# A change to a kernel

A Trainium2 kernel in raw Bass. Each change is traced through the code before it is run; then its result is given, and at the end why.

## The inputs

From the reference program:

~~~python
D_MODEL = 1024
BATCH = 1
SEQ = 256
DEPTH = 2
D_FF = 2816
EPS = 1e-6
NSA_HEADS = 8
NSA_KV_GROUPS = 2
HEAD_DIM = 64
NSA_WIDTH = NSA_HEADS * HEAD_DIM
KV_WIDTH = NSA_KV_GROUPS * HEAD_DIM
CMP_BLOCK = 32
CMP_STRIDE = 16
CMP_HIDDEN = 128
SLC_BLOCK = 64
RATIO = SLC_BLOCK // CMP_STRIDE
SLC_TOP_N = 16
WINDOW = 512
Q_BLOCK = 128
FORCE_BONUS = 1e4
CONV_WIDTH = 512
CONV_K = 3
IN_SIZES = (NSA_WIDTH, 3 * NSA_HEADS, KV_WIDTH, KV_WIDTH, KV_WIDTH, KV_WIDTH,
            KV_WIDTH, KV_WIDTH, CONV_WIDTH, CONV_WIDTH, CONV_WIDTH)
IN_COLS = sum(IN_SIZES)
IN_SPLITS = tuple(int(s) for s in np.cumsum(IN_SIZES)[:-1])
MIX_OUT = NSA_WIDTH + CONV_WIDTH
RWKV_HEAD = 64
RWKV_HEADS = D_MODEL // RWKV_HEAD
DECAY_LORA = 64
AAA_LORA = 64
GATE_LORA = 128
LNX_EPS = 64e-5
DEPTH_2 = 1
MEM_LEN = 256
SSD_HEADS = 16
SSD_HEAD_DIM = 64
SSD_INNER = SSD_HEADS * SSD_HEAD_DIM
SSD_GROUPS = 4
SSD_STATE = 128
SSD_CONV = 4
SSD_CHUNK = 128
ATT_HEADS = 16
ATT_HEAD_DIM = 64
KV_RANK = 256
def setup_inputs(seed=0):
    out = dict(first_inputs(seed))
    for name, value in second_inputs(seed + 1).items():
        if name != "x":
            out[name + "_2"] = value
    for name, value in third_inputs(seed + 2).items():
        if name != "x":
            out[name + "_3"] = value
    return out
def setup_inputs(seed=0):
    import zlib
    import numpy as np
    out = dict(_drawn_inputs(seed))
    spreads = {}
    factors = {'gla_b_gate_3': 3.42, 'gla_norm_3': 35.028, 'kv_norm_3': 23.006, 'swa_sinks_3': 64.0}
    for name, (base, spread) in spreads.items():
        noise = np.random.default_rng([zlib.crc32(name.encode()), seed]).standard_normal(out[name].shape)
        drawn = base * np.exp(spread * noise) if base else spread * noise
        out[name] = __import__('jax').numpy.asarray(drawn.astype(out[name].dtype))
    for name, factor in factors.items():
        out[name] = (out[name] * factor).astype(out[name].dtype)
    return out
~~~

## The kernel

This version passes the check below. Parts that the changes do not touch are left out, as marked.

~~~python
import itertools
from contextlib import ExitStack
import numpy as np
import concourse.bass as bass
from concourse import mybir
P = 128
D = 1024
FF = 2816
NF = FF // P
T1 = 256
T3 = 272
NPAR = 2
# ... lines 13 to 17 left out
ALPHA = 2.0 ** 0.25
# ... lines 19 to 25 left out
    at, out = 0, {}
# ... lines 27 to 46 left out
        at, n = CSTS[name]
# ... lines 48 to 79 left out
    at = np.concatenate([np.arange(16, T3), np.arange(16)]).astype(np.float32)
    ang = at[None, :] * freq[:, None].astype(np.float32)
    cos, sin, turn = np.ones((P, T3), np.float32), np.zeros((P, T3), np.float32), np.zeros((P, P), np.float32)
# ... lines 83 to 107 left out
class Line:
    def __init__(self, e, own):
        self.e, self.own, self.n, self.top = e, own, 0, {}
    def wait_ge(self, h, v):
        if self.top.get(id(h), 0) < v:
            self.top[id(h)] = v
            self.e.wait_ge(h, v)
    def mark(self, inst):
        inst.then_inc(self.own, 1)
        self.n += 1
    def turn(self):
        self.wait_ge(self.own, self.n)
    def tt(self, o, a, b, op):
        return self.e.tensor_tensor(o, a, b, op)
    def ts(self, o, a, s1, s2, op0, op1=None):
        if s2 is None:
            return self.e.tensor_scalar(o, a, s1, None, op0)
        return self.e.tensor_scalar(o, a, s1, s2, op0, op1)
    def stt(self, o, a, s, b, op0, op1):
        return self.e.scalar_tensor_tensor(o, a, s, b, op0, op1)
# ... lines 128 to 131 left out
    def act(self, o, a, f, **kw):
        return self.e.activation(o, a, f, **kw)
    def mm(self, o, a, b, first=True, final=True, loose=False):
        return self.e.matmul(o, a, b, start=first, stop=final, skip_group_check=loose)
    def mm3(self, o, a, b, first=True, final=True, loose=False):
# ... lines 137 to 143 left out
class Weights:
    def __init__(self, K):
        self.K, self.units = K, []
        self.raw, at = K.place("raw", NRAW * UNIT)
# ... lines 148 to 150 left out
        self.cvh, self.cvl, self.cvp, self.done = [K.sem(n) for n in ("cvh", "cvl", "cvp", "wdone")]
        self.at_act = self.at_dve = self.at_pool = self.nring = 0
        self.his, self.before, self.last = [], [], {}
    def add(self, *aps, spare=None, at=()):
        first, at = len(self.units), list(at)
        for i, ap in enumerate(aps):
            w, key = first + i, self.nring % NHI
            if i in at:
                key = id(spare), at.index(i) % len(spare)
                self.his.append(spare[key[1]])
            else:
                self.his.append(self.hi_[:, key * UNIT:(key + 1) * UNIT])
                self.nring += 1
            self.before.append(self.last.get(key))
            self.last[key] = w
            self.units.append(ap)
        return first
# ... lines 168 to 170 left out
    def col(self, w, k):
        return [x[:, k * P:(k + 1) * P] for x in self.views(w)]
# ... lines 173 to 178 left out
    def hi(self, act, upto):
        for w in range(self.at_act, min(upto, len(self.units))):
            act.wait_ge(self.landed[w % NRAW], 16 * (w // NRAW + 1))
            if self.before[w] is not None:
                act.wait_ge(*self.used(self.before[w]))
            r = w % NRAW * UNIT
            act.act(self.views(w)[0], self.raw[:, r:r + UNIT], ACT.Copy).then_inc(self.cvh, 1)
            self.at_act = w + 1
# ... lines 187 to 189 left out
        hi, lo = self.views(w)
        return e.tt(lo, self.raw[:, r:r + UNIT], hi.bitcast(F32), ALU.subtract)
    def lo(self, dve, upto):
        for w in range(self.at_dve, min(upto, len(self.units))):
            if w % 3 != 2:
                self.low(dve, w).then_inc(self.cvl, 1)
            self.at_dve = w + 1
    def lo_pool(self, pool, upto):
        for w in range(self.at_pool, min(upto, len(self.units))):
            if w % 3 == 2:
                self.low(pool, w).then_inc(self.cvp, 1)
            self.at_pool = w + 1
# ... lines 202 to 208 left out
class K:
    def __init__(self, nc, ctx, d, out):
# ... lines 211 to 213 left out
        self.at = (nc.sbuf_base + 63) // 64 * 64
        self.W = Weights(self)
# ... lines 216 to 218 left out
        self.xT = p3(self.place("xT", 8 * T3)[0][:, :], 8)
        h, at = self.place("hT_hi", 8 * T3)
        self.Hf, self.H = p3(h[:, :], 8), p3(self.alias("hh", at, 8 * T3)[:, :], 8)
        l, at = self.place("hT_lo", 8 * T3)
        self.Lf, self.L = p3(l[:, :], 8), p3(self.alias("hl", at, 8 * T3)[:, :], 8)
        self.HL = (self.H, self.L)
        self.yT = p3(self.place("yT", 8 * T3)[0][:, :], 8)
        self.sq_, at = self.place("sq", 8 * T3)
        self.sq, self.sqR = p3(self.sq_[:, :], 8), p3(self.alias("sqr", at, 8 * T3)[:, :], 8)
        self.rstd = p3(self.place("rstd", 3 * T3)[0][:, :], 3)
        self.tmp = p3(self.place("tmp", 4 * T3)[0][:, :], 4)
        self.small, _ = self.place("small", 464)
        self.NA = (nc.sbuf_usable_end - self.at) // 4 // 16 * 16
        self.A, self.Aat = self.place("arena", self.NA)
        self.banks = ctx.enter_context(nc.psum_tensor("ps", [P, 8, 512], F32))
        self.ps = [self.banks[:, i, :] for i in range(8)]
        self.ident, self.ones = self.c("ident"), self.c("ones")
    def place(self, name, n, dt=F32):
        at = self.at
        self.at += (4 * n + 63) // 64 * 64
        return self.nc.alloc_sbuf_tensor_at(name, [P, n], dt, offset=at), at
    def alias(self, name, at, n, dt=F32R):
# ... lines 241 to 258 left out
    def sig(self, name, n):
        b = self.count.get(name, 0)
        self.count[name] = b + n
        return Sig(self.sem(name), b, n)
# ... lines 263 to 269 left out
    def c(self, name, j=None, w=128):
        at, n = CSTS[name]
        if j is None:
            return self.cst[:, at:at + n]
        return self.cst[:, at + j * w:at + (j + 1) * w]
    def col(self, name, j):
        at = COLS[name][0] + j
        return self.cols[:, at:at + 1]
    def row(self, name):
        at, n = ROWS[name]
# ... lines 280 to 282 left out
class Enter:
    def __init__(self, K):
        self.K = K
# ... lines 286 to 289 left out
        K, W = self.K, self.K.W
# ... lines 291 to 306 left out
    def tables(self, pool):
        K, late = self.K, self.asked
# ... lines 309 to 312 left out
        pool.e.dma_start(K.rows[:, :], K.d["rows"].broadcast_to([P, NROW])).then_inc(self.c2, 16)
    def have(self, e):
        e.wait_ge(self.c2, 32)
    def x(self, k):
        return self.xl[k // 2], 16
    def upd_act(self, act, k):
        pass
# ... lines 320 to 323 left out
class Store:
    def __init__(self, K, prev):
        self.K, self.prev, self.ol = K, prev, K.sem("out")
    def pe(self, pe):
        pass
    def act(self, act):
        for k in range(8):
            self.prev.upd_act(act, k)
# ... lines 332 to 336 left out
    def sp(self, sp):
        for k in range(8):
            sp.wait_ge(*self.prev.x(k))
            sp.e.dma_start(self.K.out[k], self.K.xT[:, k, 0:T1]).then_inc(self.ol, 16)
        sp.wait_ge(self.ol, 128)
class Norm:
    def __init__(self, K, T, mult, add, bank, sq=None):
        self.K, self.T, self.mult, self.add, self.bank = K, T, mult, add, bank
        self.sq = K.sq if sq is None else sq
        self.sum, self.var, self.rs, self.spr = [K.sig(n, 1) for n in ("nsum", "nvar", "nrs", "nspr")]
# ... lines 347 to 349 left out
    def sums(self, pe, parts, first=True, final=True):
        K, ps = self.K, self.K.ps[self.bank]
        last = len(parts) - 1
        for i, (k, ready) in enumerate(parts):
            pe.wait_ge(*ready)
            for m, c, n in tiles(self.T):
                t = pe.mm(ps[0:n, m:m + 1], self.sq[:, k, c:c + n], K.ones[:, 0:1], first and i == 0 and m == 0,
                          final and i == last, True)
        if final:
            t.then_inc(self.sum.h, 1)
    def variance(self, dve, over=None, then=None):
        ps = self.K.ps[self.bank]
        dve.wait_ge(*self.sum(0))
        for n, a, b in self.parts:
            r, p = self.r[0:n, a:b], ps[0:n, a:b]
            if over is None:
                t = dve.ts(r, p, self.mult, self.add, ALU.mult, ALU.add)
            else:
                dve.turn()
                t = dve.stt(r, p, self.mult, over[0:n, a:b], ALU.mult, ALU.add)
        t.then_inc(self.var.h, 1)
        if then is not None:
            for n, a, b in self.parts:
                dve.mark(dve.ts(then[0][0:n, a:b], ps[0:n, a:b], self.mult * then[1], self.add * then[1], ALU.mult, ALU.add))
    def power(self, pool):
        half = self.K.c("half")
        pool.wait_ge(*self.var(0))
        for n, a, b in self.parts:
            t = pool.tt(self.r[0:n, a:b], self.r[0:n, a:b], half[0:n, :].broadcast_to([n, b - a]), ALU.pow)
        t.then_inc(self.rs.h, 1)
    def spread(self, pe):
        K = self.K
        pe.wait_ge(*self.rs(0))
        for m, c, n in tiles(self.T):
            t = pe.mm(self.out[:, c:c + n], self.r[0:n, m:m + 1].broadcast_to([n, P]), K.ident[0:n, 0:n])
        t.then_inc(self.spr.h, 1)
class RmsExit:
    BANK = 6
    def __init__(self, K, T, down, gain, j, half, over=None, sq=None):
        self.K, self.T, self.down, self.over = K, T, down, over
        self.sq = K.sq if sq is None else sq
        self.gain = lambda k: K.col(gain, j * 8 + k)
        f = 4.0 if half else 1.0
        self.norm = Norm(K, T, f / D, f * 1e-6, self.BANK, self.sq)
        self.y, self.ysq, self.pr, self.xu = [K.sig(*a) for a in (("y", 8), ("ysq", 8), ("pair", 3), ("xu", 8))]
        down.early = self.early
    def early(self, pe, n):
        if n == 6:
            pe.wait_ge(*self.y(0))
            self.norm.sums(pe, [(0, self.pr(0))], True, False)
        if n == 7:
            self.norm.sums(pe, [(2, self.pr(1))], False, False)
# ... lines 402 to 404 left out
    def act(self, act):
        K, T = self.K, self.T
        for n in range(8):
            act.wait_ge(*self.down.bank(n))
            act.act(self.sq[:, n, 0:T], self.down.ps(n)[:, 0:T], ACT.Square).then_inc(self.ysq.h, 1)
            if n in (1, 4):
                self.K.W.hi(act, self.down.upto(4 + n // 4))
    def dve(self, dve):
        K, T = self.K, self.T
        for n in range(8):
            if n == 6:
                self.norm.variance(dve, self.over)
            dve.wait_ge(*self.ysq(n))
            dve.cp(K.yT[:, n, 0:T], self.down.ps(n)[:, 0:T]).then_inc(self.y.h, 1)
            if n in (1, 3, 5):
                k = n - 1
                dve.tt(self.sq[:, k, 0:T], self.sq[:, k, 0:T], self.sq[:, k + 1, 0:T], ALU.add).then_inc(self.pr.h, 1)
            if n in (2, 4):
                self.K.W.lo(dve, self.down.upto(3 + n // 2))
    def pool(self, pool):
        self.K.W.lo_pool(pool, self.down.upto(5))
        self.norm.power(pool)
    def x(self, k):
        return self.xu(k)
    def upd_act(self, act, k):
        pass
    def upd_dve(self, dve, k):
        K, T = self.K, self.T
        dve.wait_ge(*self.norm.spr(0))
        x, y = K.xT[:, k, 0:T], K.yT[:, k, 0:T]
        dve.mark(dve.stt(y, y, self.gain(k), self.norm.out, ALU.mult, ALU.mult))
        dve.turn()
        dve.tt(x, x, y, ALU.add).then_inc(self.xu.h, 1)
    def upd_pool(self, pool):
        pass
# ... lines 440 to 503 stand in the diff
    def __init__(self, K, T, prev, gain, j, kept=True, led=False, bank=4):
        self.K, self.T, self.prev, self.led = K, T, prev, led
        self.lead = None
        self.gain = lambda k: K.col(gain, j * 8 + k)
        self.hh, self.hl, self.sq, self.pr = [K.sig(*a) for a in (("hh", 8), ("hl", 8), ("sq", 8), ("pair", 4))]
        if kept:
            self.rs = K.sig("rstd", 1)
        self.norm = Norm(K, T, 1.0 / D, 1e-6, bank)
        self.start = isinstance(prev, Enter)
        self.var, self.after = K.small[:, 0:3], 4e-6
    def act(self, act):
        K, T = self.K, self.T
        if self.start:
            act.wait_ge(*K.enter.gains())
            for k in range(8):
                self.high(act, k)
            K.W.hi(act, 4)
            K.enter.all(act)
            for k in range(8):
                self.square(act, k)
            return
        self.prev.upd_act(act, 0)
        for k in range(8):
            if k < 7:
                self.prev.upd_act(act, k + 1)
            self.high(act, k)
            self.square(act, k)
    def high(self, act, k):
        act.wait_ge(*self.prev.x(k))
        act.act(self.K.H[:, k, 0:self.T], self.K.xT[:, k, 0:self.T], ACT.Copy, scale=self.gain(k)).then_inc(self.hh.h, 1)
    def square(self, act, k):
        act.act(self.K.sq[:, k, 0:self.T], self.K.xT[:, k, 0:self.T], ACT.Square).then_inc(self.sq.h, 1)
    def dve(self, dve):
        K, T = self.K, self.T
# ... lines 538 to 540 left out
        for k in range(8):
# ... lines 542 to 544 left out
            dve.wait_ge(*self.hh(k))
# ... lines 546 to 551 left out
    def low(self, dve, k):
        K, T = self.K, self.T
        dve.stt(K.L[:, k, 0:T], K.xT[:, k, 0:T], self.gain(k), K.H[:, k, 0:T].bitcast(F32),
                ALU.mult, ALU.subtract).then_inc(self.hl.h, 1)
    def variance(self, dve):
        K, T = self.K, self.T
        for k in (0, 2, 4, 6):
            dve.wait_ge(*self.sq(k + 1))
            dve.tt(K.sq[:, k, 0:T], K.sq[:, k, 0:T], K.sq[:, k + 1, 0:T], ALU.add).then_inc(self.pr.h, 1)
        self.norm.variance(dve, then=(self.var, self.after))
    def pool(self, pool):
        self.prev.upd_pool(pool)
    def scale(self, act):
        act.wait_ge(*self.norm.spr(0))
        act.act(self.K.rstd[:, 2, 0:self.T], self.norm.out, ACT.Copy).then_inc(self.rs.h, 1)
    def root(self, pool):
        self.norm.power(pool)
class Again(Lazy):
    def __init__(self, K, T, lead, gain, j):
        self.K, self.T, self.prev, self.lead = K, T, lead, lead
        self.gain = lambda k: K.col(gain, j * 8 + k)
        self.hh, self.hl, self.rs = [K.sig(*a) for a in (("hh", 8), ("hl", 8), ("rstd", 1))]
        self.norm, self.start = lead.entry.norm, False
    def act(self, act):
        for k in range(8):
            act.wait_ge(*self.lead.done(k))
            self.high(act, k)
        self.lead.empty(act)
    def dve(self, dve):
        for k in range(8):
            dve.wait_ge(*self.hh(k))
            self.low(dve, k)
        self.lead.entry.variance(dve)
    def pool(self, pool):
        pass
    def root(self, pool):
        self.lead.turned(pool, self.rs)
class Split:
# ... lines 590 to 597 stand in the diff
                self.prev.upd_act(act, k + 1)
            act.wait_ge(*self.prev.x(k))
            act.act(K.H[:, k, 0:T], K.xT[:, k, 0:T], ACT.Copy).then_inc(self.hh.h, 1)
    def dve(self, dve):
        K, T = self.K, self.T
        self.prev.upd_dve(dve, 0)
# ... lines 604 to 613 stand in the diff
    def __init__(self, K, T, prev, gain, j=0, parts=True):
        self.K, self.T, self.prev, self.parts = K, T, prev, parts
        self.gain = lambda k: K.col(gain, j * 8 + k)
        self.sq, self.wh = K.sig("sq", 8), K.sig("whole", 8)
        if parts:
            self.hh, self.hl = K.sig("hh", 8), K.sig("hl", 8)
        self.norm = Norm(K, T, 1.0 / D, 1e-6, 4)
    def pe(self, pe):
        self.norm.sums(pe, [(k, self.sq(k)) for k in range(8)])
        self.norm.spread(pe)
    def act(self, act):
        K, T = self.K, self.T
        for k in range(8):
            self.prev.upd_act(act, k)
            act.wait_ge(*self.prev.x(k))
            act.act(K.sq[:, k, 0:T], K.xT[:, k, 0:T], ACT.Square).then_inc(self.sq.h, 1)
        for k in range(8 * self.parts):
            act.wait_ge(*self.wh(k))
            act.act(K.H[:, k, 0:T], K.sq[:, k, 0:T], ACT.Copy).then_inc(self.hh.h, 1)
    def dve(self, dve):
        K, T = self.K, self.T
# ... lines 635 to 637 left out
        dve.wait_ge(*self.norm.spr(0))
        for k in range(9):
# ... lines 640 to 643 left out
            if k and self.parts:
                dve.wait_ge(*self.hh(k - 1))
                dve.tt(K.L[:, k - 1, 0:T], K.sq[:, k - 1, 0:T], K.H[:, k - 1, 0:T].bitcast(F32),
                       ALU.subtract).then_inc(self.hl.h, 1)
# ... lines 648 to 650 left out
class Down:
    BANKS = (6, 7, 0, 1, 2, 3, 4, 5)
    def __init__(self, K, T, name, src, nk, ready, free=None, spare=()):
        self.K, self.T, self.src, self.nk, self.ready, self.free = K, T, src, nk, ready, free
        self.u = K.W.add(*[K.d[name][j] for j in range(nk)], spare=spare, at=range(nk - len(spare), nk))
        self.after = self.u + nk
# ... lines 657 to 659 left out
        self.early = None
    def upto(self, n):
        return min(self.after + n, self.reach)
    def ps(self, n):
        return self.K.ps[self.BANKS[n]]
    def bank(self, n):
        return self.fin(n) if n < 7 else self.K.W.used(self.u + self.nk - 1)
    def pe(self, pe):
        K, T, nk = self.K, self.T, self.nk
        ends = nk > 8
        groups = [range(3)] * ends + [(k,) for k in range(3 * ends, nk - 3)] + [range(nk - 3, nk)]
        for ks in groups:
            for n in range(8):
# ... lines 673 to 676 left out
                for k in ks:
                    K.W.need(pe, self.u + k)
                    pe.wait_ge(*self.ready(k))
                    w = [x[:, n * P:(n + 1) * P] for x in K.W.views(self.u + k)]
                    t = pe.mm3(self.ps(n)[:, 0:T], w, [x[:, k, 0:T] for x in self.src], k == 0, k == nk - 1)
                    if n == 7:
                        t.then_inc(K.W.done, 1)
                    elif k == nk - 1:
                        t.then_inc(self.fin.h, 1)
    def act(self, act):
        for k in range(self.nk - 3):
            self.K.W.hi(act, min(self.u + k + self.ahead, self.upto(3)))
# ... lines 689 to 694 left out
class Ffn:
    def __init__(self, K, T, wg, wu, wd, entry, exit_):
        self.K, self.T, self.entry = K, T, entry
# ... lines 698 to 703 left out
        self.down = Down(K, T, wd, K.hf, NF, self.hfl, lambda n: self.mul(NF - 4 + n // 2), K.spare)
        self.exit = exit_(self.down)
        self.next = len(K.W.units)
    def pair(self, j):
        i = j if j < 2 else (j + 1) % 4
        return self.K.ps[2 * i], self.K.ps[2 * i + 1]
    def unit(self, pe, u, ps):
        K, T = self.K, self.T
# ... lines 712 to 714 left out
        t.then_inc(K.W.done, 1)
    def pe(self, pe):
        K, T = self.K, self.T
        lead = self.lead
        start = lead or self.lazy and self.entry.start
        for i, k in itertools.product(range(4), range(8)) if start else [(i, k) for k in range(8) for i in range(4)]:
            pe.wait_ge(*self.entry.hl(k))
            K.W.need(pe, self.u + i)
            t = pe.mm3(K.ps[i][:, 0:T], K.W.col(self.u + i, k), [x[:, k, 0:T] for x in K.HL], k == 0, k == 7)
            if k == 7:
                t.then_inc(K.W.done, 1)
# ... lines 726 to 731 left out
        for j in range(2, NF):
# ... lines 733 to 736 left out
            if j == 2 and self.lazy:
                if lead:
                    pe.wait_ge(*self.entry.rs(0))
# ... lines 740 to 748 left out
    def act(self, act):
        K, T, W, u = self.K, self.T, self.K.W, self.u
        self.entry.act(act)
        W.hi(act, u + 8)
        if self.lazy:
            self.entry.scale(act)
        for j in range(NF):
            tmp = K.tmp[:, j % 4, 0:T]
            if j == 4 and self.lead:
                self.lead.kept(act)
            if self.lazy:
                act.wait_ge(*self.gsc(j))
                act.act(tmp, tmp, ACT.Silu).then_inc(self.sl.h, 1)
            else:
                act.wait_ge(*W.used(u + 2 * j))
                if j > 3:
                    act.wait_ge(*self.hfl(j - 4))
                act.act(tmp, self.pair(j)[0][:, 0:T], ACT.Silu).then_inc(self.sl.h, 1)
            W.hi(act, u + max(2 * j + 6, 8))
            act.wait_ge(*self.mul(j))
            act.act(K.hf[0][:, j, 0:T], tmp, ACT.Copy).then_inc(self.hfh.h, 1)
            W.hi(act, u + max(2 * j + 7, 9))
        self.down.act(act)
        self.exit.act(act)
        W.hi(act, self.next + 5)
    def dve(self, dve):
        K, T, W, u = self.K, self.T, self.K.W, self.u
        self.entry.dve(dve)
        W.lo(dve, u + 8)
        if self.lazy:
            dve.wait_ge(*self.entry.rs(0))
# ... lines 780 to 799 left out
        K, W, u = self.K, self.K.W, self.u
# ... lines 801 to 821 left out
class Param:
    def __init__(self, K, slot, *loads):
        self.K, self.slot, self.loads = K, slot, loads
        self.name = f"par{slot}"
        K.count[self.name] = K.count.get(self.name, 0) + 16 * len(loads)
        self.v = K.count[self.name]
    def view(self, i=0):
        off, w, p0, p1, _ = self.loads[i]
# ... lines 830 to 835 left out
class Mixer:
    def lin(self, pe, u, ps, src, T, ready=None):
        W = self.K.W
# ... lines 839 to 844 left out
    def first(self, pe, u, banks, src, T, ready):
        W = self.K.W
# ... lines 847 to 853 left out
class Nsa(Mixer):
    def __init__(self, K, entry, exit_):
        K.begin()
        self.K, self.entry = K, entry
# ... lines 858 to 871 left out
        self.S = buf(16 * T1, 8, 2, T1)
# ... lines 873 to 886 left out
        self.sc, self.mx, self.ex, self.pr, self.tr, self.pta, self.pv, self.oh, self.ol = [
            K.sig(n, 8) for n in ("scores", "rowmax", "exps", "probs", "turned", "pta", "pv", "oh", "ol")]
        self.down = Down(K, T1, "nsa_out", self.mix, 8, lambda k: self.ol(4 + k) if k < 4 else self.chl(k - 4), spare=spare)
# ... lines 890 to 893 left out
    def bank(self, j):
        return self.K.ps[j % 4]
    def pe(self, pe):
        K, W, ps, ev = self.K, self.K.W, self.K.ps, self.ev
# ... lines 898 to 946 left out
        K = self.K
# ... lines 948 to 956 left out
        K, m, u = self.K, w // 4, w % 4
# ... lines 958 to 972 left out
        K = self.K
# ... lines 974 to 992 left out
    def turn(self, pe, w):
        K, m, u = self.K, w // 4, w % 4
        pe.wait_ge(*self.pr(w))
        if w:
            pe.wait_ge(*self.pta(w - 1))
        else:
            pe.wait_ge(*self.fc(3))
        for r in range(2):
            h, b = 2 * u + r, K.ps[5 + r]
            for x in range(2):
                for c in range(m + 1):
                    at = (x * (m + 1) + c) * P
                    t = pe.tr(b[:, at:at + P], self.S[:, h, x, c * P:(c + 1) * P], K.ident)
        t.then_inc(self.tr.h, 1)
    def values(self, pe, w):
        K, m, u = self.K, w // 4, w % 4
# ... lines 1009 to 1024 left out
        K, W, ps, ev = self.K, self.K.W, self.K.ps, self.ev
# ... lines 1026 to 1096 left out
        K, W, ps, ev = self.K, self.K.W, self.K.ps, self.ev
# ... lines 1098 to 1143 left out
        K = self.K
# ... lines 1145 to 1152 left out
        K = self.K
# ... lines 1154 to 1162 left out
        K, z, t = self.K, self.z, self.K.tmp[:, c, 0:T1]
# ... lines 1164 to 1181 left out
        K = self.K
# ... lines 1183 to 1209 left out
        K, m, u = self.K, w // 4, w % 4
# ... lines 1211 to 1242 left out
        W = self.K.W
# ... lines 1244 to 1256 left out
class Rwkv(Mixer):
    C0 = float(np.exp(np.float64(-0.5)))
    EVERY, HOPS, NB, NS = 5, 23, 8, 5
    def __init__(self, K, entry, exit_):
        K.begin()
        self.K, self.entry = K, entry
# ... lines 1263 to 1272 left out
        W = 12288
# ... lines 1274 to 1278 left out
        hf, lf, y, sq, tmp = [flat(v) for v in (K.Hf, K.Lf, K.yT, K.sq, K.tmp)]
# ... lines 1280 to 1283 left out
        self.T = [s[:, 1536:2048].rearrange("p (i x c) -> p i x c", i=2, x=4) for s in slots]
# ... lines 1285 to 1295 left out
        self.var = [s[:, 96 + 8 * i:100 + 8 * i] for i in range(2)]
        sg = K.own
        self.xx, self.xt, self.hh, self.hl, self.xl = [
            sg(*a) for a in (("xx", 8), ("xmt", 24), ("xmh", 24), ("xml", 24), ("xlora", 3))]
# ... lines 1300 to 1316 left out
        self.down = Down(K, T1, "l1_w_o", K.HL, 8, lambda q: self.tl(q // 2), spare=spare)
# ... lines 1318 to 1346 left out
        K, W = self.K, self.K.W
# ... lines 1348 to 1365 left out
        K, ps = self.K, self.K.ps
# ... lines 1367 to 1400 left out
    def pe_hop(self, pe, i, s):
        K, ps = self.K, self.K.ps
        m, hg, cs = self.at(i)
        sl, ln = i % self.NS, i % 2
# ... lines 1405 to 1448 left out
        elif s < 14:
            lv, half = (s - 4) // 2, (s - 4) % 2
# ... lines 1451 to 1538 left out
    def upto(self, n):
        return self.u + 5 + (3 * n // 5 if n < 16 else n - 6 if n < 19 else 13 + (n - 19) // 2)
# ... lines 1541 to 1585 left out
    def act_hop(self, act, i, s):
        K, ps, C0 = self.K, self.K.ps, self.C0
        ln, sl = i % 2, i % self.NS
# ... lines 1589 to 1719 left out
    def dve_hop(self, dve, i, s):
        K, ps = self.K, self.K.ps
        m, hg, cs = self.at(i)
        ln, sl = i % 2, i % self.NS
# ... lines 1724 to 1756 left out
        elif s < 14:
            lv, half = (s - 4) // 2, (s - 4) % 2
# ... lines 1759 to 1786 left out
        elif s == 20:
            var = self.var[ln]
# ... lines 1789 to 1792 left out
        elif s == 21:
            y = self.reg(self.r, i).rearrange("p (h j) -> p h j", j=64)
            dve.wait_ge(*self.yw(i))
            dve.tt(y, y, bc(self.var[ln], 64), ALU.mult).then_inc(self.y1.h, 1)
        elif s == 22 and m:
            dve.wait_ge(*self.th(hg))
            dve.tt(K.L[:, 2 * hg:2 * hg + 2, 0:T1], self.Sb(i, 0)[:, :].rearrange("p (q t) -> p q t", q=2),
                   K.H[:, 2 * hg:2 * hg + 2, 0:T1].bitcast(F32), ALU.subtract).then_inc(self.tl.h, 1)
    def centre(self, dve, i):
# ... lines 1802 to 1811 left out
        t.then_inc(self.y0.h, 1)
# ... lines 1813 to 1834 left out
    def pool_hop(self, pool, i, s):
        K = self.K
        m, hg, cs = self.at(i)
        ln, sl = i % 2, i % self.NS
# ... lines 1839 to 1864 left out
        elif s == 20:
# ... lines 1866 to 1873 left out
            var = self.var[ln]
            pool.tt(var, var, K.c("half").broadcast_to([P, 4]), ALU.pow).then_inc(self.yw.h, 1)
# ... lines 1876 to 1884 left out
class Hybrid(Mixer):
    def __init__(self, K, entry, exit_):
# ... lines 1887 to 1945 left out
        self.s1, self.mx, self.ex, self.pr, self.tr, self.pta, self.pv, self.oh, self.ol = [
            K.sig(x, n) for x in ("scores", "rowmax", "exps", "probs", "turned", "pta", "pv", "oh", "ol")]
# ... lines 1948 to 1954 left out
    GATT = (5, 6, 7, 3, 4, 0, 1, 2)
    EARLY, LATE = 3, (0, 2, 4, 6, 8)
    def bank(self, j):
        return self.K.ps[j % 4 if j < 16 else j % 2]
    def gbank(self, x):
        return self.K.ps[6 if x == 1 else 7]
    def pe(self, pe):
        K, W, ps, ev = self.K, self.K.W, self.K.ps, self.ev
        self.first(pe, self.u, ps[0:4], K.HL, T1, self.entry.hl)
        tw, kw = [p3(self.pt.view(i), 8) for i in range(2)]
        pe.wait_ge(*self.pt.have())
        for m in range(2):
            for k in range(8):
                t = pe.mm(ps[6][:, 32 * m:32 * m + 32], K.xT[:, k, m * P:(m + 1) * P], tw[:, k, :], k == 0, k == 7)
        t.then_inc(self.tk.h, 1)
        for k in range(8):
            t = pe.mm(ps[7][0:64, 0:T1], kw[:, k, :], K.xT[:, k, 0:T1], k == 0, k == 7)
        t.then_inc(self.kx.h, 1)
        for j in range(4, 42):
            pe.wait_ge(*ev(j - (4 if j < 16 else 2)))
            self.lin(pe, self.u + j, self.bank(j), K.HL, T1)
            if j == 8:
# ... lines 1977 to 1997 left out
        pe.wait_ge(*self.yn(7))
# ... lines 1999 to 2070 left out
    def group(self, pe, n):
        m, gr = n // 4, n % 4
        tc = slice(m * P, (m + 1) * P)
        G, L, _ = self.gbanks(n)
# ... lines 2075 to 2176 left out
    def turn(self, pe, w):
        K, m, u = self.K, w // 8, w % 8
        pe.wait_ge(*self.pr(w))
        if w > 1:
            pe.wait_ge(*self.pta(w - 2))
        else:
            pe.wait_ge(*self.uve(w))
        for r in range(2):
            for c in range(m + 1):
                at = (r * (m + 1) + c) * P
                t = pe.tr(K.ps[4 + w % 2][:, at:at + P], self.S[:, w % 4, r, c * P:(c + 1) * P], K.ident)
        t.then_inc(self.tr.h, 1)
# ... lines 2189 to 2335 left out
    def dve(self, dve):
# ... lines 2337 to 2453 left out
        for k in range(9):
# ... lines 2455 to 2462 left out
            if k:
                dve.wait_ge(*self.ma(k - 1))
                dve.wait_ge(*self.mh(k - 1))
                dve.tt(self.mp[1][:, k - 1, :], self.merged[:, k - 1, :], self.mp[0][:, k - 1, :].bitcast(F32),
                       ALU.subtract).then_inc(self.ml.h, 1)
# ... lines 2468 to 2479 left out
    def decays(self, dve):
        dve.wait_ge(*self.t0(0))
        dve.wait_ge(*self.sp1(0))
        dve.stt(self.dt, self.dt, 0.0, self.scr, ALU.max, ALU.add).then_inc(self.sp2.h, 1)
# ... lines 2484 to 2488 left out
    def conv(self, dve, j):
# ... lines 2490 to 2498 left out
        dve.stt(v, u[:, 0:T1], wc[0], v, ALU.mult, ALU.add).then_inc(self.cv.h, 1)
    def decay(self, dve, n):
        K, m, gr = self.K, n // 4, n % 4
        G, L, _ = self.gbanks(n)
# ... lines 2503 to 2551 left out
    def rowmax(self, dve, w):
# ... lines 2553 to 2567 left out
        dve.ts(mx, mx, -1.0, None, ALU.mult).then_inc(self.mx.h, 1)
    def probs(self, dve, w):
# ... lines 2570 to 2577 left out
        t.then_inc(self.pr.h, 1)
    def pool(self, pool):
# ... lines 2580 to 2586 left out
        for j in range(42):
# ... lines 2588 to 2594 left out
            if j == 34:
                pool.wait_ge(*self.yv(0))
                pool.tt(self.nr, self.nr, K.c("half").broadcast_to([P, 8]), ALU.pow).then_inc(self.yw.h, 1)
# ... lines 2598 to 2608 left out
class Mem(Mixer):
    def __init__(self, K, entry, exit_):
# ... lines 2611 to 2618 left out
        self.mT = [K.over("mT" + "hl"[i], 13312 + 2048 * i, 8, T1) for i in range(2)]
# ... lines 2620 to 2623 left out
        self.st = [(K.small[:, 8 * w:8 * w + 1], K.small[:, 8 * w + 1:8 * w + 2]) for w in range(8)]
        self.mh, self.ml = K.sig("me_hi", 4), K.sig("me_lo", 4)
        self.ev = Evacs(K, "A" * 16)
        self.vf, self.ve, self.va = sg("me_v", 3), sg("me_vd", 2), sg("me_va", 2)
        self.sc, self.mx, self.ex, self.pr, self.tr, self.pta, self.pv, self.oh, self.ol = [
            K.sig(x, 8) for x in ("scores", "rowmax", "exps", "probs", "turned", "pta", "pv", "oh", "ol")]
        self.down = Down(K, T1, "w_mo", K.HL, 8, lambda k: self.ol(k // 2 * 2 + 1), spare=spare)
        self.exit = exit_(self.down)
        self.next = len(K.W.units)
    def bank(self, j):
        return self.K.ps[2 + j % 4 if j < 8 else j % 2]
# ... lines 2635 to 2651 stand in the diff
                self.scores(pe, j - 9)
                self.scores(pe, j - 8)
        for k in range(8):
            w = self.u + 16 + k
            W.need(pe, w)
            hi, lo = W.views(w)
            for m in range(2):
                for h in range(2):
                    t = pe.mm3(ps[4 + 2 * m + h][:, :], [x[:, k, m * P:(m + 1) * P] for x in self.mT],
# ... lines 2661 to 2663 left out
            t.then_inc(W.done, 1)
# ... lines 2665 to 2682 left out
    def turn(self, pe, w):
        pe.wait_ge(*self.pr(w))
        if w > 1:
            pe.wait_ge(*self.pta(w - 2))
        for c in range(2):
            t = pe.tr(self.K.ps[w % 2][:, c * P:(c + 1) * P], self.S[:, w, c * P:(c + 1) * P], self.K.ident)
        t.then_inc(self.tr.h, 1)
# ... lines 2690 to 2699 left out
    def act(self, act):
# ... lines 2701 to 2703 left out
        for j in range(17):
# ... lines 2705 to 2715 left out
            if j > 9 and j % 2 == 0:
                for w in (j - 10, j - 9):
                    mx, den = self.st[w]
                    act.wait_ge(*self.mx(w))
                    act.act(self.S[:, w, :], ps[2 + w % 2][:, 0:T1], ACT.Exp, bias=mx, accum_out=den).then_inc(self.ex.h, 1)
# ... lines 2721 to 2735 left out
    def dve(self, dve):
# ... lines 2737 to 2758 left out
        for w in range(8):
# ... lines 2760 to 2762 left out
            dve.tt(K.L[:, 2 * h:2 * h + 2, c], ps[w % 4][:, 0:T1].rearrange("p (i t) -> p i t", i=2),
                   K.H[:, 2 * h:2 * h + 2, c].bitcast(F32), ALU.subtract).then_inc(self.ol.h, 1)
# ... lines 2765 to 2772 left out
    def early_dve(self, dve):
        mem = p3(self.pm.view(), 8)
        dve.wait_ge(*self.pm.have())
        for q in range(0, 8, 2):
            dve.wait_ge(*self.mh(q // 2))
            dve.tt(self.mT[1][:, q:q + 2, :], mem[:, q:q + 2, :], self.mT[0][:, q:q + 2, :].bitcast(F32),
                   ALU.subtract).then_inc(self.ml.h, 1)
    def rowmax(self, dve, w):
# ... lines 2781 to 2784 left out
        dve.ts(mx, mx, -1.0, None, ALU.mult).then_inc(self.mx.h, 1)
    def probs(self, dve, w):
# ... lines 2787 to 2791 left out
        dve.ts(s, s, den, None, ALU.mult).then_inc(self.pr.h, 1)
# ... lines 2793 to 2805 left out
class Enter3:
# ... lines 2807 to 2818 left out
    def act(self, act):
        pass
# ... lines 2821 to 2827 left out
    def x(self, k):
        return self.prev.x(k)
    def upd_act(self, act, k):
        self.prev.upd_act(act, k)
        if k == 0:
            act.wait_ge(*self.mc(0))
# ... lines 2834 to 2840 left out
class Gla(Mixer):
# ... lines 2842 to 2964 left out
    def sums(self, pe, h):
        K = self.K
        pe.wait_ge(*self.oq(h))
        pe.wait_ge(*(self.ov(h - 1) if h else self.ac(3)))
        for i in range(2):
            for m, c, n in TILES:
                t = pe.mm(K.ps[2][0:n, 384 + m:385 + m], self.o2[:, i, c:c + n], K.ones[:, 0:1],
                          i == 0 and m == 0, i == 1, True)
        t.then_inc(self.osm.h, 1)
    def spread(self, pe, h):
        K = self.K
        pe.wait_ge(*self.orr(h))
        if h:
            pe.wait_ge(*self.osc(h - 1))
        for m, c, n in TILES:
            t = pe.mm(K.ps[3][:, c:c + n], self.r[h][0:n, m:m + 1].broadcast_to([n, P]), K.ident[0:n, 0:n])
        t.then_inc(self.osp.h, 1)
# ... lines 2982 to 3133 left out
    def variance(self, dve, h):
        dve.wait_ge(*self.osm(h))
        for n, a, b in ((P, 0, 2), (16, 2, 3)):
            t = dve.ts(self.r[h][0:n, a:b], self.K.ps[2][0:n, 384 + a:384 + b], 1.0 / 256, 1e-6, ALU.mult, ALU.add)
        t.then_inc(self.ov.h, 1)
# ... lines 3139 to 3151 left out
    def pool(self, pool):
# ... lines 3153 to 3157 left out
        for j in range(24):
            W.lo_pool(pool, self.u + j + 6)
            if j in self.SUM:
                h = self.SUM.index(j)
                r, half = self.r[h], K.c("half")
# ... lines 3163 to 3191 left out
class Shared(Mixer):
# ... lines 3193 to 3206 left out
    def done(self, k):
# ... lines 3208 to 3240 left out
    def act(self, act):
        self.entry.act(act)
# ... lines 3243 to 3285 left out
    def x(self, k):
        return self.entry.prev.x(k)
    def upd_act(self, act, k):
        pass
# ... lines 3290 to 3408 left out
    def turn(self, pe, w):
        b = self.K.ps[4]
        pe.wait_ge(*self.pr(w))
        if w:
            pe.wait_ge(*self.pta(w - 1))
        else:
            pe.wait_ge(*self.tb(0))
        for r in range(2):
            pe.tr(b[:, r * P:(r + 1) * P], self.row(w)[:, 176 * r:176 * r + P], self.K.ident)
        t = pe.tr(b[0:48, 256:384], self.row(w)[:, P:176], self.K.ident)
        t.then_inc(self.tr.h, 1)
# ... lines 3420 to 3788 left out
~~~

## The check

Each version is built for the chip and then run in the instruction-level simulator with its race detector on. The run must end, and the outputs must be finite and agree with the reference within bounds. A version can fail by a data race, a semaphore race, a deadlock, NaN or inf, wrong values, a read of memory that it has not written, or a refusal by the build. The simulator fills memory that was never written with NaN and refuses most reads of bytes that still belong to an earlier tile.

## Change 1, to the kernel above

~~~diff
--- before.py
+++ after.py
@@ -440,64 +440,116 @@
 class LayerExit:
     def __init__(self, K, T, down, n, half):
         self.K, self.T, self.down, self.n = K, T, down, n
-        self.f = 2.0 if half else 1.0
-        self.norm = Norm(K, T, 1.0 / D, self.f * self.f * 1e-5, 6)
-        self.y, self.mn, self.yc, self.ysq, self.pr = [
-            K.sig(*a) for a in (("y", 8), ("mean", 1), ("yc", 8), ("ysq", 8), ("pair", 3))]
+        self.f = 1.0 / (ALPHA * (2.0 if half else 1.0))
+        self.y, self.mn, self.yc, self.ysq = [K.sig(*a) for a in (("y0", 1), ("mean", 1), ("yc", 8), ("ysq", 8))]
+        self.sum, self.off, self.var, self.rs, self.spo, self.spr = [
+            K.sig(s, 1) for s in ("lsum", "loff", "lvar", "lrs", "lspo", "lspr")]
         self.yn, self.xa = K.sig("yn", 8), K.sig("xa", 8)
-        self.mean = down.ps(2)
-    def means(self, pe):
-        K, T = self.K, self.T
-        pe.wait_ge(*self.y(2))
-        for k in range(8):
-            pe.wait_ge(*self.y(k))
-            t = pe.mm(self.mean[:, 0:T], K.ones, K.yT[:, k, 0:T], k == 0, k == 7)
-        t.then_inc(self.mn.h, 1)
-    def squares(self):
-        return [(2 * i, self.pr(i)) for i in range(3)] + [(k, self.ysq(k)) for k in (6, 7)]
+        self.r, self.nd, self.v, self.q = [K.small[:, at:at + 2] for at in (300, 304, 308, 312)]
+        self.first, self.sums, self.ob, self.rb = [down.ps(i) for i in (0, 1, 0, 1)]
+        down.early = self.early
+    def bias(self, k):
+        return self.K.col(f"ln{self.n}_b_2", k)
+    def early(self, pe, n):
+        if n == 2:
+            pe.wait_ge(*self.y(0))
+            pe.mm(self.first[:, 0:self.T], self.K.ones, self.K.yT[:, 0, 0:self.T]).then_inc(self.mn.h, 1)
+        if n == 4:
+            pe.wait_ge(*self.yc(1))
+            self.add(pe, 0)
+        if n > 3:
+            self.add(pe, n - 3)
+    def add(self, pe, k):
+        K = self.K
+        pe.wait_ge(*self.yc(k))
+        if k:
+            for m in range(2):
+                pe.mm(self.sums[:, 4 + m:5 + m], K.yT[:, k, m * P:(m + 1) * P], K.ones[:, 0:1], False, k == 7, True)
+        pe.wait_ge(*self.ysq(k))
+        for m in range(2):
+            t = pe.mm(self.sums[:, m:m + 1], K.sq[:, k, m * P:(m + 1) * P], K.ones[:, 0:1], k == 0 and m == 0, k == 7, True)
+        if k == 7:
+            t.then_inc(self.sum.h, 1)
+    def tail(self, pe):
+        for k in (5, 6, 7):
+            self.add(pe, k)
+    def spread(self, pe, of, ready, to, done):
+        pe.wait_ge(*ready(0))
+        for m in range(2):
+            t = pe.mm(to[:, m * P:(m + 1) * P], of[:, m:m + 1].broadcast_to([P, P]), self.K.ident)
+        t.then_inc(done.h, 1)
+    def offset(self, pe):
+        self.spread(pe, self.nd, self.off, self.ob, self.spo)
+    def root(self, pe):
+        self.spread(pe, self.r, self.rs, self.rb, self.spr)
     def pe(self, pe):
-        self.means(pe)
-        self.norm.sums(pe, self.squares())
-        self.norm.spread(pe)
+        self.tail(pe)
+        self.offset(pe)
+        self.root(pe)
     def act(self, act):
         K, T = self.K, self.T
-        K.W.hi(act, self.down.upto(5))
+        K.W.hi(act, self.down.upto(4))
         for k in range(8):
             act.wait_ge(*self.yc(k))
             act.act(K.sq[:, k, 0:T], K.yT[:, k, 0:T], ACT.Square).then_inc(self.ysq.h, 1)
+            if k == 3:
+                K.W.hi(act, self.down.upto(5))
     def dve(self, dve):
         K, T = self.K, self.T
-        for n in range(8):
-            dve.wait_ge(*self.down.bank(n))
-            dve.stt(K.yT[:, n, 0:T], K.xT[:, n, 0:T], ALPHA * self.f, self.down.ps(n)[:, 0:T],
-                    ALU.mult, ALU.add).then_inc(self.y.h, 1)
-            if n in (2, 4):
-                K.W.lo(dve, self.down.upto(3 + n // 2))
+        y = lambda k: K.yT[:, k, 0:T]
+        x = lambda k: K.xT[:, k, 0:T]
+        c = self.first[:, 0:T]
+        dve.wait_ge(*self.down.bank(0))
+        dve.stt(y(0), self.down.ps(0)[:, 0:T], self.f, x(0), ALU.mult, ALU.add).then_inc(self.y.h, 1)
+        K.W.lo(dve, self.down.upto(4))
         dve.wait_ge(*self.mn(0))
-        dve.wait_ge(*self.y(7))
-        for k in range(8):
-            y = K.yT[:, k, 0:T]
-            dve.stt(y, self.mean[:, 0:T], -1.0 / D, y, ALU.mult, ALU.add).then_inc(self.yc.h, 1)
-            if k in (3, 5, 7):
-                i = k - 3
-                dve.wait_ge(*self.ysq(i + 1))
-                dve.tt(K.sq[:, i, 0:T], K.sq[:, i, 0:T], K.sq[:, i + 1, 0:T], ALU.add).then_inc(self.pr.h, 1)
-        self.norm.variance(dve)
+        dve.wait_ge(*self.y(0))
+        dve.stt(y(0), c, -1.0 / P, y(0), ALU.mult, ALU.add).then_inc(self.yc.h, 1)
+        dve.mark(dve.stt(y(1), c, -1.0 / P, x(1), ALU.mult, ALU.add))
+        for k in range(1, 8):
+            if k < 7:
+                dve.mark(dve.stt(y(k + 1), c, -1.0 / P, x(k + 1), ALU.mult, ALU.add))
+            dve.wait_ge(*self.down.bank(k))
+            dve.turn()
+            dve.stt(y(k), self.down.ps(k)[:, 0:T], self.f, y(k), ALU.mult, ALU.add).then_inc(self.yc.h, 1)
+            if k == 4:
+                K.W.lo(dve, self.down.upto(5))
+        dve.wait_ge(*self.sum(0))
+        dve.ts(self.nd, self.sums[:, 4:6], -1.0 / D, None, ALU.mult).then_inc(self.off.h, 1)
+        dve.wait_ge(*self.off(0))
+        dve.mark(dve.tt(self.q, self.nd, self.nd, ALU.mult))
+        dve.turn()
+        dve.mark(dve.stt(self.v, self.sums[:, 0:2], 1.0 / D, self.q, ALU.mult, ALU.subtract))
+        dve.turn()
+        dve.ts(self.v, self.v, 0.0, 1e-5 / ALPHA ** 2, ALU.max, ALU.add).then_inc(self.var.h, 1)
+        dve.wait_ge(*self.spo(0))
+        dve.wait_ge(*self.yc(7))
+        for k in range(self.AHEAD):
+            self.centred(dve, k)
+    AHEAD = 3
+    def centred(self, dve, k):
+        y = self.K.yT[:, k, 0:self.T]
+        dve.wait_ge(*self.ysq(k))
+        dve.mark(dve.tt(y, y, self.ob[:, 0:self.T], ALU.add))
     def pool(self, pool):
-        self.K.W.lo_pool(pool, self.down.upto(5))
-        self.norm.power(pool)
+        K = self.K
+        K.W.lo_pool(pool, self.down.upto(5))
+        pool.wait_ge(*self.var(0))
+        pool.tt(self.r, self.v, K.c("half").broadcast_to([P, 2]), ALU.pow).then_inc(self.rs.h, 1)
     def x(self, k):
         return self.xa(k)
     def upd_act(self, act, k):
         K, T = self.K, self.T
         act.wait_ge(*self.yn(k))
-        act.act(K.xT[:, k, 0:T], K.yT[:, k, 0:T], ACT.Identity,
-                bias=K.col(f"ln{self.n}_b_2", k)).then_inc(self.xa.h, 1)
+        act.act(K.xT[:, k, 0:T], K.yT[:, k, 0:T], ACT.Identity, bias=self.bias(k)).then_inc(self.xa.h, 1)
     def upd_dve(self, dve, k):
         K, T = self.K, self.T
-        dve.wait_ge(*self.norm.spr(0))
+        dve.wait_ge(*self.spr(0))
         y = K.yT[:, k, 0:T]
-        dve.stt(y, y, K.col(f"ln{self.n}_g_2", k), self.norm.out, ALU.mult, ALU.mult).then_inc(self.yn.h, 1)
+        dve.turn()
+        dve.stt(y, y, K.col(f"ln{self.n}_g_2", k), self.rb[:, 0:T], ALU.mult, ALU.mult).then_inc(self.yn.h, 1)
+        if k + self.AHEAD < 8:
+            self.centred(dve, k + self.AHEAD)
     def upd_pool(self, pool):
         pass
 class Lazy:
@@ -590,8 +642,15 @@
     def __init__(self, K, T, prev):
         self.K, self.T, self.prev = K, T, prev
         self.hh, self.hl = K.sig("hh", 8), K.sig("hl", 8)
+        self.beside = isinstance(prev, LayerExit)
     def act(self, act):
         K, T = self.K, self.T
+        if self.beside:
+            for k in range(8):
+                act.wait_ge(*self.prev.yn(k))
+                act.act(K.H[:, k, 0:T], K.yT[:, k, 0:T], ACT.Identity, bias=self.prev.bias(k)).then_inc(self.hh.h, 1)
+                self.prev.upd_act(act, k)
+            return
         self.prev.upd_act(act, 0)
         for k in range(8):
             if k < 7:
@@ -604,10 +663,14 @@
         for k in range(8):
             if k < 7:
                 self.prev.upd_dve(dve, k + 1)
-            dve.wait_ge(*self.prev.x(k))
             dve.wait_ge(*self.hh(k))
-            dve.tt(K.L[:, k, 0:T], K.xT[:, k, 0:T], K.H[:, k, 0:T].bitcast(F32),
-                   ALU.subtract).then_inc(self.hl.h, 1)
+            if self.beside:
+                dve.stt(K.L[:, k, 0:T], K.yT[:, k, 0:T], self.prev.bias(k), K.H[:, k, 0:T].bitcast(F32),
+                        ALU.add, ALU.subtract).then_inc(self.hl.h, 1)
+            else:
+                dve.wait_ge(*self.prev.x(k))
+                dve.tt(K.L[:, k, 0:T], K.xT[:, k, 0:T], K.H[:, k, 0:T].bitcast(F32),
+                       ALU.subtract).then_inc(self.hl.h, 1)
     def pool(self, pool):
         self.prev.upd_pool(pool)
 class Full:
@@ -2635,17 +2698,16 @@
     def pe(self, pe):
         K, W, ps, ev = self.K, self.K.W, self.K.ps, self.ev
         prev = self.entry.prev
-        if self.early:
-            prev.means(pe)
         for j in range(16):
             if j > 3:
                 pe.wait_ge(*ev(j - 4 if j < 10 else j - 2))
             elif self.early:
-                pe.wait_ge(*prev.y(7))
+                pe.wait_ge(*prev.yc(7))
+            if j == 1 and self.early:
+                prev.tail(pe)
             if j == 2 and self.early:
-                prev.norm.sums(pe, prev.squares())
-            if j == 3 and self.early:
-                prev.norm.spread(pe)
+                prev.offset(pe)
+                prev.root(pe)
             self.lin(pe, self.u + j, self.bank(j), self.mT if j < 8 else K.HL, T1,
                      (lambda k: self.ml(k // 2)) if j < 8 else self.entry.hl)
             if j > 8 and j % 2:
~~~

### Trace

1. Inventory, in the diff's order.
   - `LayerExit`: drops `Norm`. It adds semaphores `y0`, `lsum`, `loff`, `lvar`, `lrs`, `lspo`, `lspr` and uses `K.small` columns 300-313 in four pairs. With `BANKS = (6, 7, 0, ...)`, `first` and `ob` are bank 6, and `sums` and `rb` are bank 7. It hooks `down.early`.
   - `act`: `hi` goes to `upto(4)` first, and to `upto(5)` after square 3.
   - `dve`: y is scaled by 1/(ALPHA f), shifted by the mean of block 0, and corrected by `nd` later.
   - `pool`: one power on [128,2]. `upd_dve` adds `centred(k+3)`.
   - `Split`: when `beside`, H and L come from yT plus the bias, and the wait on `prev.x(k)` goes.
   - `Mem.pe`: `tail` before j=1, `offset` and `root` before j=2.

2. Arithmetic. The old y was ALPHA·f·x + down with eps f²·1e-5. The new y is x + down/(ALPHA·f), so the matching eps is 1e-5/ALPHA². The code adds `1e-5 / ALPHA ** 2`.
   - c is the sum of y(0) over 128 partitions, and every block gets -c/P. Block 0 then sums to zero, so skipping its column sum (`if k:`) is exact.
   - `nd` = -sum/D, and v = sumsq/D - nd² through `(sums * 1/D) - q`. `centred` adds nd, which subtracts the mean. The values agree.

3. Do the PE sums accumulate properly? At n=4, `add(0)` issues column 0 with start true, which clears the bits of bank 7 on all four quadrants. Column 1 has start false and finds its bit clear, so it overwrites. `add(1)` writes columns 4 and 5 with start false, also clear, so they overwrite. n=5, 6, 7 add blocks 2, 3, 4, and `tail` adds 5, 6, 7. All eight squares and seven sums are present. This is the first-matmul rule of the Trainium skill's PSUM page.

4. Are banks 6 and 7 free when reused?
   - The ones matmul at n=2 waits `y(0)`, incremented by the stt that reads bank 6.
   - `add(0)` at n=4 follows `pe.wait_ge(*self.yc(1))`, incremented by the stt that reads bank 7.
   - DVE last reads c for y(7), in trip k=6. `offset` overwrites bank 6 only after `off(0)`, issued after all eight `yc`.
   - `root` overwrites bank 7 after `rs(0)`, which follows `var(0)`, after DVE read columns 0:2 and 4:6. No overlap remains.

5. DVE hazards in the loop. y(1) is marked, then in trip k=1 y(2) is marked, and `turn` waits both before y(1) is rewritten. In trip 7 nothing is prewritten, and `turn` covers y(7). In-place y(0) waits `y(0)`. `nd` waits `off(0)`, and q and v have turns. `upd_dve(0)` turns after `centred` 0..2, and `upd_dve(k)` turns before using block k, centred three trips earlier. `centred(7)` is issued in `upd_dve(4)`. ACT reads are held by `ysq(k)`, PE reads by `spo(0)`.

6. Can the early waits deadlock? At n=4 PE waits `ysq(1)`, and ACT first does `hi` to `upto(4)`. `RmsExit.act` also converts to `upto(4)` at n=1, before ysq(2) and ysq(3), while its `early(7)` needs pair 1. That amount is therefore compatible with an unfinished last group there.
   - At n=7 PE waits `ysq(4)`, and ACT does `hi` to `upto(5)` after square 3. If unit after+4 reused a slot of one of the last three down units, whose `W.done` comes only at n=7, ACT and PE would block each other. `RmsExit` does its `upto(5)` after ysq(4), which `early(7)` does not need, so it proves nothing here.
   - `upto` clamps with `self.reach`, set among left-out lines with the ring sizes. Last units may also sit in `spare`, outside the ring. No printed line shows a cycle, though this one stays unproven.

7. Does the raw ring add a cycle? DVE runs `lo` to `upto(4)` right after y(0), waiting only on ACT's first `hi`. Its `lo` to `upto(5)` follows yc(4), and ACT reaches that conversion after square 3, which needs yc(3). No cycle appears. Pool's `lo_pool` waits the same conversions and precedes only the power.

8. `K.sq` is now written while down is still running. `RmsExit` does that too when its `sq` is None. Whether a `spare` view covers `K.sq` in the layers with `LayerExit` is decided in left-out lines.

9. `Mem.pe`. j=0..3 use banks 2..5, which are down.ps(4..7), read out by yc(4..7), and `yc(7)` is waited. j=0 needs `ml`, from `early_dve`. In the passing code DVE waited for the sums at j=2 inside the exit, so `ml` already came before that point. Now DVE waits `sum(0)`, given before the j=1 projection, which is earlier. At j=2, `offset` and `root` need only DVE and Pool. DVE's `mn(0)` comes from Down itself.

10. Later use of banks 6 and 7. Ffn starts on banks 0..3 and Mem on 2..5, then 0 and 1. Any full product over `entry.hl` needs hl(7), issued by DVE after its last reads of `ob` and `rb`. So the first products close it.

11. `Split` beside. ACT waits `yn(k)`, writes H, then xT. DVE waits `hh(k)` and forms (yT + bias) - H, so yT is finished, H is written, and the operands resemble `Lazy.low`.
   - Who reads xT without waiting now? Hybrid reads `K.xT` on PE behind `entry.hl`. With `DEPTH_2 = 1` the single Hybrid follows the first network, apparently not a `LayerExit`.
   - Next LayerExit: DVE reads xT after `down.bank(0)`. ACT has by then run evacuations or Silu behind the xT write in its queue, which is strict FIFO by the Trainium skill's TensorE page, and their semaphores feed the chain. The Lazy entry behind `Enter3` still waits `prev.x(k)`.

12. Legality. The broadcast [P,1] stationary with `K.ident` has the form of `Norm.spread`. Each stt has at most one PSUM input. Pool touches only SBUF. The small columns lie below 464, and written pairs precede their reads. Seven more semaphore names come in, the total unseen.

13. Weighing. The riskiest new access is PE's sums into bank 7 during down, closed by the `yc(1)` wait. What stays open is the `upto(5)` conversion against the last group (hang) and an overlap on `K.sq`. Neither follows from printed lines. The forecast is a pass.

Verdict before the run: it passes the check (chance of passing: 75 in 100).

### Result

The version failed with a data race.

~~~text
RaceCondition: Single-core race (core 0)
READ(xT_56) without proper synchronization with prior op WRITE(xT_56) which is Activation instruction #1025, but this READ is only synchronized with Activation instructions through #1024.
Prior Instruction I-4180 : ACT Activation out=[dt.float32@xT_56_set+1904:[[2176, 128], [1, 256]]] in=[dt.float32@yT_61_set+1904:[[2176, 128], [1, 256]], dt.float32@cols_54_set+207:[[592, 128], [1, 1]], 1, 0] func=ActivationFunctionType.Identity  update:S[s_xa]++1
Current Instruction I-27046 :  PE Matmult out=[dt.float32@ps_set+3072:[[4096, 128], [1, 32]]] in=[dt.float32@par_52_set+224:[[4096, 128], [1, 32]], dt.float32@xT_56_set+1904:[[2176, 128], [1, 128]]] start_tensor_calc=False stop_tensor_calc=True tile_size=(128, 128) tile_position=(0, 0) 
~~~

## Trying a fix

The message says that a PE matmul reads `xT` at element 1904 without being ordered after the ACT write, instruction #1025; PE is ordered only through #1024. With T3 = 272, 1904 is 7·272, so block 7. Offset 3072 in `ps` is bank 6, which names the `tk` product of `Hybrid.pe`. Step 11 saw this reader but dismissed it, supposing no `LayerExit` before it.

In the beside branch of `Split.act`, ACT writes `K.H` block 7 (`hh`), then `xT` block 7 (`xa`). `hl(7)` now follows only `hh(7)`, since the change dropped `dve.wait_ge(*self.prev.x(k))` there. Blocks 0 to 6 precede `hh(7)` on ACT; block 7 does not.

PE needs `xa(7)` before its raw `xT` reads. Waiting there covers the `kx` product too and leaves `Split` shortened for `Mem`.

~~~diff
--- before.py
+++ after.py
@@ -2027,4 +2027,5 @@
         tw, kw = [p3(self.pt.view(i), 8) for i in range(2)]
         pe.wait_ge(*self.pt.have())
+        pe.wait_ge(*self.entry.prev.x(7))
         for m in range(2):
             for k in range(8):
~~~

`prev.x(7)` is `xa(7)`, the eighth increment, so its wait covers every `xT` block before both raw products. ACT gives it in `Split.act` after `yn(7)`, which DVE must already have given for `hl(7)`; no cycle arises, and no semaphore or space is added. The remaining risk is a second reader of `xT`, or an early writer of `yT`, in left-out lines, and the `upto(5)` or `K.sq` questions of steps 6 and 8. A pass is more likely than not. Chance of passing: 85 in 100.

The patched version passed the check.

The run confirms that `xT` block 7 was the missing order, and the race detector finds nothing else; the patched version was not run on a chip. The patch cures the fault with a real wait on the write. The two raw products of `Hybrid.pe` now wait for ACT's last `xT` write, while `Split` stays as changed. The printed lines show no second place to mend.

## Why change 1 failed

A wait orders the reader only after what the awaited increment itself follows. `hl` became a signal about H and yT, and `hl(k)` says nothing of the ACT write of `xT` block k, issued after the H write of that block. The passing kernel made H from xT behind `prev.x(k)`, and DVE waited `prev.x(k)` as well, so `hl` implied xT. The other wait printed before the raw products, `pt.have()`, concerns only the loaded parameters.

On a chip the engines synchronise only through semaphores, by the Trainium skill's overview, so stale xT could be read. The first four products normally leave time (likely, not run).

The trace in hindsight. Step 11 went wrong. It found the reader, "Hybrid reads `K.xT` on PE behind `entry.hl`", and dismissed it with "the single Hybrid follows the first network, apparently not a `LayerExit`". The predecessor's class was guessed from `DEPTH_2 = 1`. The update of `s_xa` in the message shows that it is a `LayerExit`. Whether the `beside` branch could serve Hybrid had to stay open, since the printed lines did not rule it out.

The same step calls ACT's FIFO order a cover for the next exit's xT reads; the patched version agrees in the simulator.

Step 6 left a possible hang at `upto(5)` and step 8 an overlap on `K.sq`. The patched version keeps both places, so neither is a fault in the simulator. Step 9's "given before the j=1 projection" holds: `tail` gives `sum(0)` between the j=0 projection, which waits `ml`, and the j=1 projection. Step 13 carried step 11's error on: its list of what stays open leaves out Hybrid's direct reads of xT.

To carry over. When a change derives a ready signal from another buffer and drops the wait on the old one, list every reader of the old buffer that relied on that signal, and for each find another chain of waits that orders it after the write, or add a wait.
